# A change to a kernel

A Trainium2 kernel in Tile. Each change is traced through the code before it is run; then its result is given, and at the end why.

## The inputs

From the reference program:

~~~python
D_MODEL = 2048
BATCH = 1
SEQ = 256
DEPTH = 1
DEC_BATCH = 8
DEC_SEQ = 4
PAST_LEN = 2048
PAGE_SIZE = 128
D_CONV = D_MODEL // 2
CONV_A_WIDTH = 3
N_HEADS = 8
HEAD_DIM = 128
D_GDN = N_HEADS * HEAD_DIM
GDN_CONV_WIDTH = 4
CHUNK = 64
D_FF = 4 * D_MODEL
ALPHA = (2 * DEPTH) ** 0.25
BETA_INIT = (8 * DEPTH) ** -0.25
LN_EPS = 1e-5
NORM_EPS = 1e-6
SPLITS = (D_CONV, D_CONV, D_CONV, D_GDN, D_GDN, D_GDN, D_GDN, N_HEADS, N_HEADS, D_MODEL, D_MODEL)
D_PROJ = sum(SPLITS)
kernel_name = 'hybrid_shortconv_gdn_deepnorm_step'
_drawn_inputs = setup_inputs
def setup_inputs(seed: int = 0) -> dict:
    key = jax.random.key(seed)
    ks = jax.random.split(key, 24)
    f32 = jnp.float32
    nrm = lambda k, shape, s: jax.random.normal(k, shape, f32) * s
    col_scale = jnp.concatenate([
        jnp.ones((2 * D_CONV,), f32), jnp.full((D_CONV,), BETA_INIT, f32),
        jnp.ones((2 * D_GDN,), f32), jnp.full((D_GDN,), BETA_INIT, f32),
        jnp.ones((D_GDN + 2 * N_HEADS + 2 * D_MODEL,), f32)])
    dt = jnp.exp(jax.random.uniform(ks[5], (DEPTH, N_HEADS), f32, np.log(1e-3), np.log(1e-1)))
    return {
        'x_prompt': nrm(ks[0], (BATCH, SEQ, D_MODEL), 1.0),
        'x_sample': nrm(ks[1], (DEC_BATCH, DEC_SEQ, D_MODEL), 1.0),
        'state_conv_a': nrm(ks[2], (DEPTH, DEC_BATCH, CONV_A_WIDTH - 1, D_CONV), 1.0),
        'state_gdn_conv': nrm(ks[3], (DEPTH, DEC_BATCH, GDN_CONV_WIDTH - 1, 3 * D_GDN), 1.0),
        'state_gdn': nrm(ks[4], (DEPTH, DEC_BATCH, N_HEADS, HEAD_DIM, HEAD_DIM), 0.1),
        'w_in': nrm(ks[6], (DEPTH, D_MODEL, D_PROJ), D_MODEL ** -0.5) * col_scale,
        'conv_a_w': nrm(ks[7], (DEPTH, CONV_A_WIDTH, D_CONV), CONV_A_WIDTH ** -0.5),
        'gdn_conv_w': nrm(ks[8], (DEPTH, GDN_CONV_WIDTH, 3 * D_GDN), GDN_CONV_WIDTH ** -0.5),
        'a_log': jnp.log(jax.random.uniform(ks[9], (DEPTH, N_HEADS), f32, 1.0, 16.0)),
        'dt_bias': dt + jnp.log(-jnp.expm1(-dt)),
        'gdn_norm_w': 1.0 + nrm(ks[10], (DEPTH, HEAD_DIM), 0.02),
        'w_a_out': nrm(ks[11], (DEPTH, D_CONV, D_MODEL), BETA_INIT * D_CONV ** -0.5),
        'w_b_out': nrm(ks[12], (DEPTH, D_GDN, D_MODEL), BETA_INIT * D_GDN ** -0.5),
        'w_o': nrm(ks[13], (DEPTH, D_MODEL, D_MODEL), BETA_INIT * D_MODEL ** -0.5),
        'ln1_g': 1.0 + nrm(ks[14], (DEPTH, D_MODEL), 0.02),
        'ln1_b': nrm(ks[15], (DEPTH, D_MODEL), 0.02),
        'w_up': nrm(ks[16], (DEPTH, D_MODEL, D_FF), BETA_INIT * D_MODEL ** -0.5),
        'w_down': nrm(ks[17], (DEPTH, D_FF, D_MODEL), BETA_INIT * D_FF ** -0.5),
        'ln2_g': 1.0 + nrm(ks[18], (DEPTH, D_MODEL), 0.02),
        'ln2_b': nrm(ks[19], (DEPTH, D_MODEL), 0.02),
    }
def setup_inputs(seed=0):
    import zlib
    import numpy as np
    out = dict(_drawn_inputs(seed))
    spreads = {}
    factors = {'gdn_norm_w': 32.5, 'ln1_g': 7.372, 'ln1_b': 7.294, 'ln2_g': 8.091, 'ln2_b': 8.28}
    for name, (base, spread) in spreads.items():
        noise = np.random.default_rng([zlib.crc32(name.encode()), seed]).standard_normal(out[name].shape)
        drawn = base * np.exp(spread * noise) if base else spread * noise
        out[name] = __import__('jax').numpy.asarray(drawn.astype(out[name].dtype))
    for name, factor in factors.items():
        out[name] = (out[name] * factor).astype(out[name].dtype)
    return out
~~~

## The kernel

This version passes the check below. Parts that the changes do not touch are left out, as marked.

~~~python
from contextlib import ExitStack
import numpy as np
import concourse.bass as bass
import concourse.tile as tile
from concourse import mybir
from concourse._compat import with_exitstack
F32 = mybir.dt.float32
F32R = mybir.dt.float32r
I32 = mybir.dt.int32
AF = mybir.ActivationFunctionType
ALU = mybir.AluOpType
PSUM = bass.MemoryType.PSUM
P = 128
# ... lines 14 to 19 left out
H = 8
# ... lines 21 to 52 left out
    same = k // 4 == m // 4
# ... lines 54 to 89 left out
def hybrid_kernel(ctx: ExitStack, tc: tile.TileContext, A):
# ... lines 91 to 101 left out
    def nm(s):
        counter[0] += 1
        return f"{s}{counter[0]}"
    def gtile():
        n = nm("g")
        return gp.tile([P, 512], F32, tag="g", name=n)
    def bc(ap, n):
        sh = list(ap.shape)
        return ap.unsqueeze(len(sh)).to_broadcast(sh + [n])
    def bmid(ap, n):
        sh = list(ap.shape)
        return ap.unsqueeze(1).to_broadcast([sh[0], n] + sh[1:])
    act, dve, pe, gps, sp = nc.scalar, nc.vector, nc.tensor, nc.gpsimd, nc.sync
    def tt(out, a, b, op):
        dve.tensor_tensor(out=out, in0=a, in1=b, op=op)
    def stt(out, a, s, b, o0, o1):
        dve.scalar_tensor_tensor(out=out, in0=a, scalar=s, in1=b, op0=o0, op1=o1)
    MUL, ADD, SUB, MIN, MAX = ALU.mult, ALU.add, ALU.subtract, ALU.min, ALU.max
# ... lines 120 to 131 left out
    def load(i):
        if i >= len(blocks):
            return
        gi, r0, k0, _, _ = blocks[i]
        t = wp.tile([P, KB, GW], F32, tag="raw", name=nm("raw"))
# ... lines 137 to 140 left out
    def split_hi(i, step=KB):
        if i < len(blocks):
            his[i] = wp.tile([P, KB, GW], F32R, tag="hi", name=nm("hi"))
            for k in range(0, KB, step):
                act.copy(his[i][:, k:k + step], raw[i][:, k:k + step])
    def split_lo(i, step=KB):
        if i < len(blocks):
            los[i] = wp.tile([P, KB, GW], F32R, tag="lo", name=nm("lo"))
# ... lines 149 to 151 left out
    def matmuls(i):
        gi, r0, k0, first, last = blocks[i]
        if first:
            gi["ps"] = acp.tile([P, 2, 512], F32, tag="acc", name=nm("acc"))
# ... lines 156 to 161 left out
        for k in range(kb):
            for t in range(gi["cols"] // P):
# ... lines 164 to 167 left out
                st = first and k == 0
# ... lines 169 to 181 left out
    ao0 = ap_.tile([P, 2, H, NT], F32, tag="ao", name="ao0").rearrange("p a h t -> p (a h t)")
# ... lines 183 to 189 left out
    def msk(n):
        a, b = CI_AT[n]
        return ci[:, a:b]
# ... lines 193 to 205 left out
    gd = {}
    acts_x = lambda: (xh, xl)
    hooks = {}
    def conv_evac(sec, G, p):
        def piece(t):
            hh = 2 * p + t
            ti = sec * 8 + 4 * G + hh
            tl = {}
            def f(ps):
                gpool = gd["pool"]
                w1 = gpool.tile([P, 640], F32, tag="w1", name=nm("w1"), bufs=2)
# ... lines 217 to 219 left out
                gps.memset(pad[:, 0:3], 0.0)
                gps.tensor_copy(sm[:, :, 0:3], hw[:, ti, 0:24].rearrange("p (b j) -> p b j", j=3))
# ... lines 222 to 227 left out
                gps.tensor_copy(stB[:, ti, :].rearrange("p (g j) -> p g j", j=3),
                                pad[:, 256:319].rearrange("p (g s) -> p g s", s=7)[:, :, 0:3])
            def f2(ps):
                cv = tl["cv"]
                cs = cv[:, 259:315].rearrange("p (b s) -> p b s", s=7)[:, :, 0:4]
                if sec == 2:
                    act.activation(gd["v", G][:, hh // 2, :, hh % 2, :],
                                   cv[:, 0:NP_].rearrange("p (c x) -> p c x", c=4), AF.Silu)
                    act.activation(gd["vs", G][:, hh], cs, AF.Silu)
                else:
                    side_ = hh % 2 if sec == 1 else 1 - hh % 2
                    act.activation(gd["kq", G][:, hh, :, side_, :],
                                   cv[:, 0:NP_].rearrange("p (c x) -> p c x", c=4), AF.Silu)
                    act.activation(gd["kqs", G][:, 1 - sec, hh], cs, AF.Silu)
# ... lines 242 to 248 left out
    for G in range(2):
        mark["kqv", G] = len(blocks)
        for sec, c0 in ((1, C_K), (0, C_Q), (2, C_V)):
            for p in range(2):
                add_group(w_in, c0 + 512 * G + GW * p, 0, KT, acts_x, conv_evac(sec, G, p))
        mark["kqv_end", G] = len(blocks)
    def h_evac(p):
        def f(ps):
            hs = gd["pool"].tile([P, 2, NT], F32, tag="hs", name=nm("hs"))
            act.copy(hs, ps[:, :, 0:NT])
            gd["hs"] = hs
        return [f]
    def gc_evac(p):
        def f(ps):
            pool_ = gd["pool"]
            pc, cc = (pool_.tile([P, 640], F32, tag="w1", name=nm("w1"), bufs=2).rearrange("p (t c) -> p t c", t=2)
                      for _ in range(2))
            gd["pc"], gd["cc"] = pc, cc
            hs = gd["hs"]
            gps.memset(pc[:, :, 0:2], 0.0)
            tt(pc[:, :, 2:258], ps[:, :, 0:NP_], hs[:, :, 0:NP_], MUL)
            for t in range(2):
                sm = pc[:, t, 258:306].rearrange("p (b s) -> p b s", s=6)
                gps.tensor_copy(sm[:, :, 0:2], hwa[:, 2 * p + t, 0:16].rearrange("p (b j) -> p b j", j=2))
                tt(sm[:, :, 2:6], ps[:, t, NP_:NT].rearrange("p (b s) -> p b s", s=4),
                   hs[:, t, NP_:NT].rearrange("p (b s) -> p b s", s=4), MUL)
        def f2(ps):
            pc, cc = gd["pc"], gd["cc"]
            for t in range(2):
# ... lines 278 to 282 left out
                gps.tensor_copy(stA[:, ti, :].rearrange("p (g j) -> p g j", j=2),
                                pc[:, t, 256:310].rearrange("p (g s) -> p g s", s=6)[:, :, 0:2])
        return [f, f2]
    def gb_evac(p):
        def f(ps):
            cc = gd["cc"]
            tt(gd["ao"][:, 0, 2 * p:2 * p + 2, 0:NP_], ps[:, :, 0:NP_], cc[:, :, 0:NP_], MUL)
            for t in range(2):
                tt(gd["ao"][:, 0, 2 * p + t, NP_:NT].rearrange("p (b s) -> p b s", s=4),
# ... lines 292 to 299 left out
    def z_evac(p):
        def f(ps):
            sz = gd["pool"].tile([P, 2, NT], F32, tag="hs", name=nm("sz"))
            act.activation(sz, ps[:, :, 0:NT], AF.Silu)
            o = gd["ao"][:, 1, 2 * p:2 * p + 2, :]
# ... lines 305 to 310 left out
    def sig_evac(ps):
        sg = ph["pool"].tile([P, 2, NT], F32, tag="sg", name=nm("sg"), bufs=2)
# ... lines 313 to 318 left out
    def yb_evac(p):
        def f(ps):
# ... lines 321 to 324 left out
            t = ph["pool"].tile([P, 2, NT], F32, tag="yt", name=nm("yt"), bufs=2)
# ... lines 326 to 336 left out
    def wo_evac(p):
        q = slice(2 * p, 2 * p + 2)
        def resid(ps):
            pl = ph["pool"]
            if p == 0:
                ph["dl"] = pl.tile([P, KT, NX], F32R, tag="R3", name="dl")
                ph["dh"] = pl.tile([P, KT, NX], F32R, tag="R4", name="dh")
                t = ap_.tile([P, 2, H, NT], F32, tag="ao", name="lns").rearrange("p a h t -> p (a h) t")
# ... lines 345 to 350 left out
            ph["s"] = pl.tile([P, 2, NT], F32, tag="yt", name=nm("s"), bufs=2)
# ... lines 352 to 354 left out
            if p:
                tt(dd, dd, bmid(ph["c"], 2), SUB)
        def shift(ps):
            cps = gtile()
# ... lines 359 to 361 left out
            tt(dd, dd, bmid(ph["c"], 2), SUB)
        def scaled(ps):
            dd, qa, da = ph["s"], ph["qa"], ph["da"]
            sd = ph["pool"].tile([P, 2, NT], F32, tag="sg", name=nm("sd"), bufs=2)
# ... lines 366 to 370 left out
        def sums(ps):
# ... lines 372 to 375 left out
            else:
                s2 = ph["pool"].tile([P, 2, NT], F32, tag="sg", name=nm("sq"), bufs=2)
# ... lines 378 to 393 left out
    def norms(ps):
        qa, da = ph["qa"], ph["da"]
        s1, s2 = gtile(), gtile()
# ... lines 397 to 407 left out
    def residual1(p):
        tl = {}
        def f():
            _, _, av, nb = ph["ln"]
            q = slice(2 * p, 2 * p + 2)
            t = ph["pool"].tile([P, 2, NT], F32, tag="yt", name=nm("x1"), bufs=2)
            tt(t, ph["dh"][:, q, 0:NT], ph["dl"][:, q, 0:NT], ADD)
            tt(t, t, bmid(av, 2), MUL)
# ... lines 416 to 427 left out
    def up_evac(c, p):
        tl = {}
        def f(ps):
            pl = ph["pool"]
            _, _, av, nb = ph["ln"]
            if p == 0:
                ph["hh"] = xp.tile([P, KT, NT], F32R, tag="XH", name=nm("hh"))
                ph["hl"] = xp.tile([P, KT, NT], F32R, tag="XL", name=nm("hl"))
            s = slice(2 * p, 2 * p + 2)
            r = pl.tile([P, 2, NT], F32, tag="sg", name=nm("r"), bufs=2)
            q = pl.tile([P, 2, NT], F32, tag="yt", name=nm("r2"), bufs=2)
            w = pl.tile([P, 2, 2], F32, tag="w2", name=nm("w2"), bufs=2)
            act.copy(w, ps[:, :, NT:NX])
            tt(q, ps[:, :, 0:NT], bmid(av, 2), MUL)
# ... lines 442 to 451 left out
    def down_evac(c, p):
# ... lines 453 to 455 left out
        if c == 3:
# ... lines 457 to 459 left out
            def rest(ps):
                for g in hold:
                    for _ in g:
# ... lines 463 to 470 left out
    def collect(ps):
# ... lines 472 to 477 left out
        act.copy(R[:, 1, :, 3:5], bc(ones[:, 0:2], 2))
        act.mul(R[:, 1, :, 5], ones[:, 0:2], 0.0)
    def tail_consts():
# ... lines 481 to 484 left out
        gps.dma_start(ph["g2"][:, 1024:D], A["ln2_g"][:, 1024:D].to_broadcast([P, D - 1024]))
        gps.dma_start(ph["b0"], A["ln2_b"][:, 1024:1536].to_broadcast([P, 512]))
        gps.dma_start(ph["late"], A["cf"][:, NL:])
        for j in range(4):
            for t, n in (("gs", "ln2_g"), ("bs", "ln2_b")):
                row = A[n].rearrange("o (k j f) -> o k j f", j=4, f=P)[:, :, j, :]
                gps.dma_start(ph[t][32 * j:32 * j + 32, :].rearrange("p (k f) -> p k f", k=4),
                              row.to_broadcast([32, 4, P]))
    def tail_tiles():
        pl = ph["pool"]
        g4 = pl.tile([P, D + 512], F32R, tag="R4", name="g4")
        ph["m5"], ph["st5"] = g4[0:6, 0:D], g4[0:6, D:D + 512]
        r5 = pl.tile([P, KT * NX], F32, tag="R3", name="r5")
# ... lines 498 to 504 left out
        sp.dma_start(r5[0:3, 0:D], A["ln2_g"].to_broadcast([3, D]))
        sp.dma_start(r5[3:6, 0:D], A["ln2_b"].to_broadcast([3, D]))
        sp.dma_start(ph["g2f"], A["ln2_g"][:, 0:1024].rearrange("o (k p) -> p (o k)", p=P))
        gps.memset(ph["fin"][:, :, 0], 15.0 * P)
# ... lines 509 to 516 left out
    def turned(k, record=None):
        if k == 0:
            ph["Y"] = ap_.tile([P, 2, D], F32, tag="ao", name="Y")
        a, Y = ph["acc"], ph["Y"]
        gv = gtile()[:, 0:256].rearrange("p (b c) -> p b c", b=2)
# ... lines 522 to 525 left out
        def scaled():
            c = slice(P * k, P * k + P)
            tt(Y[:, :, c], gv, bmid(ph["g2"][:, c], 2), MUL)
# ... lines 529 to 534 left out
    def sample_tile(w):
# ... lines 536 to 539 left out
        g2 = gtile()[:, 0:P]
# ... lines 541 to 552 left out
    def final(ps):
# ... lines 554 to 567 left out
        def widen(n, b):
            if n not in wide:
                wide[n] = acp.tile([P, 2, 512], F32, tag="acc", name=nm("acc"))
# ... lines 571 to 577 left out
        act.copy(R[:, 0, :, 3:5], bc(sd, 2))
        m = mv[:, :, 0]
        dve.tensor_scalar(out=R[:, 0, :, 0:2], in0=bc(m, 2), scalar1=-1.0, scalar2=None, op0=MUL)
# ... lines 581 to 584 left out
        pr = [gtile() for _ in range(2)]
        def rows_of(s_):
            for b in range(2):
                pe.transpose(pr[s_][0:6, b * P:b * P + P], R[:, s_, b, :].bitcast(F32), ident)
            act.copy(ph["st5"][:, 256 * s_:256 * s_ + 256], pr[s_][0:6, 0:256])
        rows_of(0)
        stt(r, m, -1.0, rs, MUL, MUL)
        stt(R[:, 1, :, 0:2], bc(m, 2), -1.0, bc(rs, 2), MUL, MUL)
# ... lines 593 to 610 left out
        def rank_tile(b, n):
            t = gtile()
            rank(t, 1, b, n, True)
            return t
        pq = gtile()
        pe.matmul(pq[:, 0:2], cst("quart"), mq, start=True, stop=True)
# ... lines 617 to 620 left out
        tt(dv, mq[:, 0:1], pq[:, 0:1], SUB)
        tt(dv, dv, dv, MUL)
        dve.tensor_copy(me, pq[:, 0:2])
# ... lines 624 to 626 left out
        pq2 = gtile()
# ... lines 628 to 635 left out
        gps.tensor_tensor(out=ph["gs"], in0=ph["gs"], in1=ph["bs"], op=ADD)
        act.mul(Ys, Ys, qs)
        gps.tensor_tensor(out=Ys, in0=Ys, in1=ph["gs"], op=ADD)
# ... lines 639 to 665 left out
    def busy(n):
        wps = gtile()
        for _ in range(n):
# ... lines 669 to 684 left out
    gps.tensor_copy(tx.tile([P, 1], F32, name="seen"), xr[1][:, 1, 511:512])
    for g in range(4):
        c, c2 = slice(768 * g, 768 * g + 768), slice(256 * g, 256 * g + 256)
        gps.dma_start(hwr[28 * g:28 * g + 24, :], A["state_gdn_conv"][0].rearrange("b j c -> (b j) c")[:, c])
        gps.dma_start(hwr[28 * g + 24:28 * g + 28, :], A["gdn_conv_w"][0][:, c])
        gps.dma_start(har[19 * g:19 * g + 16, :], A["state_conv_a"][0].rearrange("b j c -> (b j) c")[:, c2])
        gps.dma_start(har[19 * g + 16:19 * g + 19, :], A["conv_a_w"][0][:, c2])
    lnr = tx.tile([33, P], F32, name="lnr")
    gps.memset(epsc[:, 0:1], LN_EPS)
    gps.memset(epsc[:, 1:2], NORM_EPS)
    gps.memset(epsc[:, 2:3], 1.28e-10)
    def x_tile(k):
        i, kk = k // 4, k % 4
        g = gtile()
# ... lines 699 to 703 left out
    def hist_tiles():
        g = gtile()
        for u in range(4):
            pe.transpose(g[:, u * 112:u * 112 + 112], hwr[:, u * P:(u + 1) * P], ident[0:112, 0:112])
        g2 = gtile()
# ... lines 709 to 718 left out
    G_ = {}
    def gates():
        wba = gd["pool"].tile([P, KT, 32], F32R, tag="S0", name="wba")
        act.copy(wba[:, :, 0:16], wbar)
        tt(wba[:, :, 16:32], wbar, wba[:, :, 0:16], SUB)
        for _ in range(3):
            yield
        gb = gtile()
# ... lines 727 to 733 left out
        ba = gd["pool"].tile([P, 2, NT], F32, tag="hs", name="ba")[0:32, 0, :]
        act.copy(ba, gb[0:32, 0:NT])
        yield
        gt = gtile()
# ... lines 738 to 751 left out
        tt(u, bs[:, :, 8:16], bmid(arow[:, 1, :], 3), ADD)
# ... lines 753 to 756 left out
        stt(e, w, 1.0, e, SUB, SUB)
        act.activation(w, w, AF.Ln)
        tt(w, w, e, SUB)
        stt(w, u, 0.0, w, MAX, ADD)
        stt(g, w, -1.0, bmid(ea, 3), MUL, MUL)
        g2 = cp.tile([P, 2, 8, 2], F32, name="g2")
        tt(g2, bc(g[:, 0:2, :], 2), cst("hmask").unsqueeze(1).unsqueeze(1).to_broadcast([P, 2, 8, 2]), MUL)
        gm = cp.tile([P, 8, 8], F32, name="gm")
        tt(gm, bmid(g[:, 2, :], 8), bc(cst("bm3"), 8), MUL)
        for _ in range(3):
            yield
        q = gtile()
        gp_ = g[:, 0:2, :]
        pe.matmul(q[:, 0:16], cst("lcum"), gp_, start=True, stop=True)
        pe.matmul(q[:, 16:32], cst("lrem"), gp_, start=True, stop=True)
        pe.matmul(q[:, 32:64], ones, g2.rearrange("p a b c -> p (a b c)"), start=True, stop=True)
        pe.matmul(q[:, 64:128], ones, gm.rearrange("p a b -> p (a b)"), start=True, stop=True)
        pe.matmul(q[:, 128:136], cst("lcums"), g[:, 2, :], start=True, stop=True)
        pe.matmul(q[:, 136:144], cst("lrems"), g[:, 2, :], start=True, stop=True)
        pe.matmul(q[:, 144:160], cst("lsp"), be[:, 2, :, :], start=True, stop=True)
        ge = cp.tile([P, 96], F32, name="gexp")
        qt = cp.tile([P, 6, 2, 8], F32, name="qt")
        act.activation(qt[:, 0:2], q[:, 0:32].rearrange("p (q b h) -> p q b h", q=2, b=2), AF.Exp)
        act.activation(ge, q[:, 32:128], AF.Exp)
        act.mul(qt[:, 2], q[:, 0:16].rearrange("p (b h) -> p b h", b=2), -1.0)
        act.mul(qt[:, 3], qt[:, 0], -1.0)
        act.copy(qt[:, 4:6], be[:, 0:2].rearrange("p b q h -> p q b h"))
        gpt = cp.tile([P, 6, 4, 4], F32, name="gpt")
        gsw = cp.tile([P, 4, 4], F32, name="gsw")
        qv = qt.rearrange("p q b (r a) -> p a q b r", a=2)
        gv = gpt.rearrange("p q (b s) r -> p s q b r", s=2)
        gw = gsw.rearrange("p (b s) r -> p s b r", s=2)
        for half in range(2):
            src = slice(64 * half, 64 * half + 64)
            for par in range(2):
                gps.tensor_copy(gv[64 * par:64 * par + 64, half], qv[src, par])
                gps.tensor_copy(gw[64 - 64 * par:128 - 64 * par, half], qv[src, par, 0])
        srep = cp.tile([P, 2, 8], F32, name="srep")
        act.activation(srep[:, 0], q[:, 136:144], AF.Exp)
        act.copy(srep[:, 1], q[:, 144:152])
        s4 = cp.tile([P, 4, 8], F32, name="s4")
        s1 = cp.tile([P, 4, 2], F32, name="s1")
        tt(s4, q[:, 128:160].rearrange("p (q h) -> p q h", h=8), bmid(cst("sel"), 4), MUL)
        dve.tensor_reduce(out=s1.rearrange("p a b -> p (a b)"), in_=s4.rearrange("p q (g h) -> p (q g) h", h=4),
                          axis=mybir.AxisListType.X, op=ADD)
        sx = cp.tile([P, 4, 2], F32, name="sx")
        act.activation(sx[:, 0:2, :], s1[:, 0:2, :], AF.Exp)
        dve.tensor_scalar(out=sx[:, 2, :], in0=sx[:, 0, :], scalar1=-1.0, scalar2=None, op0=MUL)
        dve.tensor_scalar(out=sx[:, 3, :], in0=s1[:, 0, :], scalar1=-1.0, scalar2=None, op0=MUL)
        G_.update(srep=srep, eg=gpt[:, 0], kd=gpt[:, 1], ngc=gpt[:, 2], neg=gpt[:, 3], beta=gpt[:, 4], g=gpt[:, 5], egs=gsw,
                  egl=ge[:, 0:32].rearrange("p (b h c) -> p b h c", b=2, c=2),
                  egls=ge[:, 32:96].rearrange("p (b h) -> p b h", b=8),
                  s_g=s1[:, 3, :], s_beta=s1[:, 2, :], s_eg=sx[:, 0, :], s_kd=sx[:, 1, :],
                  s_neg=sx[:, 2, :], s_ngc=sx[:, 3, :])
        yield
    def four(ap):
        return ap.rearrange("p (h t) -> p h t", h=4).unsqueeze(2).to_broadcast([P, 4, 4, 32])
    def gdn(G):
        pl = gd["pool"]
        hs = slice(4 * G, 4 * G + 4)
        pr = slice(2 * G, 2 * G + 2)
        kq, kqs, vf, vfs = gd["kq", G], gd["kqs", G], gd["v", G], gd["vs", G]
        S0 = pl.tile([P, 4, 8, P], F32, tag="S0", name=nm("S0"))
        for hh in range(4):
            gps.dma_start(S0[:, hh], A["state_gdn"][0, :, 4 * G + hh].rearrange("b d e -> d b e"))
        def T(shape, tag):
            return pl.tile(shape, F32, tag=tag, name=nm(tag))
        def qc(ap):
            return ap.rearrange("p c r -> p (c r)")
        b4 = T([P, 1152], "b4")
        Es, Ts, Xs, nMs, aTs, Us, vs, vns, junk2 = (b4[:, P * u:P * u + P] for u in range(9))
        kqm = b4.rearrange("p (a x) -> p a x", a=2)
        sqr = T([P, 1024], "vmh")
# ... lines 830 to 846 stand in the diff
            for hh in range(4):
                pe.transpose(kv[:, hh, :], kq[:, hh, c].rearrange("p s x -> p (s x)"), ident)
# ... lines 849 to 855 stand in the diff
        tt(gl, bc(G_["g"][:, :, pr], 64),
           cst("lc").unsqueeze(1).unsqueeze(1).to_broadcast([P, 4, 2, 64]), MUL)
        ssv = ss[:, 0:16].rearrange("p (a c r) -> p a c r", a=2, c=4)
        for par in range(2):
            act.copy(ssv[rows[par], 0], red[rows[par], :, par::2])
            act.copy(ssv[rows[par], 1], red[rows[par], :, 1 - par::2])
        sp2 = gtile()
        pe.transpose(sp2[:, 0:128], kst, ident)
        pe.transpose(sp2[:, 128:256], qst, ident)
        gps.tensor_copy(wide, four(kst))
        yield
        ktr = gtile()
        for hh in range(4):
            pe.transpose(ktr[:, hh * P:hh * P + P], rep4[:, hh * P:hh * P + P], ident)
        kr = T([P, 4, P], "kr")
        for u in range(2):
            act.activation(junk, sp2[:, u * P:u * P + P], AF.Square, accum_out=ss[:, 16 + u:17 + u])
        act.copy(kr, ktr.rearrange("p (h d) -> p h d", h=4))
        act.activation(sqr[:, 0:512], ktr, AF.Square)
        dve.tensor_reduce(out=ss[:, 18:22], in_=sqr[:, 0:512].rearrange("p (h d) -> p h d", h=4),
                          axis=mybir.AxisListType.X, op=ADD)
        yield
        glf = gl.rearrange("p c r x -> p (c r x)")
        glx = pl.tile([P, 2, 512], F32R, tag="vml", name=nm("glx"))
        act.copy(glx[:, 0], glf)
        tt(glx[:, 1], glf, glx[:, 0], SUB)
        yield
        yield
        gr = gtile()
        for u in range(2):
            pe.matmul(gr, hmr, glx[:, u], start=(u == 0), stop=(u == 1))
        nr = T([P, 22], "nr")
        rn = T([P, 22], "rn")
# ... lines 889 to 899 stand in the diff
        srk, snk = rn[:, 16:17], nr[:, 16:17]
        tt(rsc, G_["srep"][:, :, hs], bmid(rn[:, 18:22], 2), MUL)
        tt(sc[:, 1:2], G_["s_beta"][:, G:G + 1], srk, MUL)
        stt(sc[:, 2:3], sc[:, 1:2], -1.0, srk, MUL, MUL)
        E = T([P, 4, 2, 64], "E")
        tt(E, gr.rearrange("p (c r x) -> p c r x", c=4, r=2), bc(G_["ngc"][:, :, pr], 64), ADD)
        Ef = E.rearrange("p c r x -> p (c r) x")
        tt(Ef, Ef, bmid(cst("mbias"), 8), ADD)
# ... lines 908 to 914 stand in the diff
            for hh in range(4):
                par = hh % 2
# ... lines 917 to 923 stand in the diff
        U = T([P, 8, 64], "U")
# ... lines 925 to 934 stand in the diff
        u8 = sqr[:, 64:128].rearrange("p (q j) -> p q j", q=8)
        t8 = sqr[:, 128:192].rearrange("p (q j) -> p q j", q=8)
        i8 = cst("i8")
        tt(Tm, nM, bmid(cst("mask8"), 8), MUL)
        dve.tensor_reduce(out=n8, in_=Tm.rearrange("p q (b j) -> p q j b", b=8), axis=mybir.AxisListType.X, op=ADD)
        tt(n8, n8, bmid(cst("i8u"), 8), MUL)
        tt(n8, n8, bmid(i8, 8), ADD)
        tt(X.rearrange("p q (k j) -> p q k j", k=8), n8.unsqueeze(2).to_broadcast([P, 8, 8, 8]),
           i8.unsqueeze(1).unsqueeze(3).to_broadcast([P, 8, 8, 8]), MUL)
        Xf = X.rearrange("p q c -> p (q c)")
        mx = pl.tile([P, 2, 512], F32R, tag="vml", name=nm("mx"))
        kso = T([P, 2, P], "kso")
        pk = gtile()
        def spread_kq(p):
            for par in range(2):
                for u in range(2):
                    gps.tensor_copy(kqm[:, par, 32 * u:32 * u + 544].rearrange("p (b x) -> p b x", x=68)[:, :, 0:4],
                                    kqs[:, u, 2 * p + par])
        def states_of(p):
            o = pk[:, p * P:p * P + P]
            for b in range(8):
                for par in range(2):
                    pe.matmul(o[rows[par]], kqm[:, par, 64 * b:64 * b + 64], S0[:, 2 * p + par, b, :],
                              start=(b == 0), stop=(b == 7))
            for par in range(2):
# ... lines 960 to 970 stand in the diff
        gps.tensor_tensor(out=mx[:, 1], in0=Xf, in1=mx[:, 0], op=SUB)
        yield
        yield
        n88 = gtile()
        for u in range(2):
            pe.matmul(n88, bo8, mx[:, u], start=(u == 0), stop=(u == 1))
        nb = n88.rearrange("p (q k j) -> p q k j", q=8, k=8)
        dve.tensor_copy(u8, bmid(i8, 8))
        for j in range(1, 8):
            tt(t8[:, :, 0:j + 1], u8[:, :, 0:j + 1], nb[:, :, 0:j + 1, j], MUL)
            dve.tensor_reduce(out=u8[:, :, j], in_=t8[:, :, 0:j + 1], axis=mybir.AxisListType.X, op=ADD)
# ... lines 982 to 1006 stand in the diff
            gps.tensor_tensor(out=S0[:, hh], in0=S0[:, hh], in1=bc(G_["egls"][:, :, 4 * G + hh], P), op=MUL)
        kr3 = pl.tile([P, 4, P], F32R, tag="kr3", name=nm("kr3"))
        def lows(out, src, side_):
            hi = pl.tile([P, 4, P], F32R, tag="gl", name=nm("hi4"))
            act.copy(hi, src)
            stt(out, hi, cst("nlow")[:, side_:side_ + 1], src, MUL, ADD)
        def sample():
            sp1 = gtile()
            pe.matmul(sp1[:, 0:128], kst, kst, start=True, stop=True)
            pe.matmul(sp1[:, 128:256], kst, qst, start=True, stop=True)
            pe.matmul(sp1[:, 256:384], G_["s_g"][:, G:G + 1].to_broadcast([P, P]), cst("l4"), start=True, stop=True)
            pe.transpose(sp1[:, 384:512], vfs.rearrange("p h b t -> p (h b t)"), ident)
            stt(Es, sp1[:, 256:384], G_["s_ngc"][:, G:G + 1], cst("mbias4"), ADD, ADD)
            act.activation(Es, Es, AF.Exp)
            act.mul(vs, sp1[:, 384:512], snk)
            gps.tensor_tensor(out=kr, in0=kr, in1=bc(rsc[:, 0], P), op=MUL)
            stt(nMs, sp1[:, 0:128], sc[:, 2:3], Es, MUL, MUL)
            stt(aTs, sp1[:, 128:256], srk, Es, MUL, MUL)
            tt(Us, nMs, cst("mask1s"), MUL)
            tt(Us, Us, ident, ADD)
            dve.transpose(out=Ts, in_=Us)
            yield
            yield
            for hh in range(2):
                decay(hh)
            pxs = gtile()
            pe.matmul(pxs[:, 0:P], nMs, Ts, start=True, stop=True)
            act.copy(Xs, pxs[:, 0:P])
            stt(vs, kso[:, 0, :], G_["s_neg"][:, G:G + 1], vs, MUL, ADD)
            act.mul(osm, kso[:, 1, :], G_["s_eg"][:, G:G + 1])
            yield
            for hh in range(2, 4):
                decay(hh)
            pqs = gtile()
            pe.matmul(pqs[:, 0:P], Xs, Us, start=True, stop=True)
            dve.copy_predicated(Us, msk("s"), pqs[:, 0:P])
            lows(kr3, kr, 0)
            yield
            act.copy(wide, four(Us))
            yield
            pv_ = gtile()
            pe.matmul(pv_[:, 0:P], Us, vs, start=True, stop=True)
            act.mul(vns, pv_[:, 0:P], sc[:, 1:2])
            vtr = gtile()
            for hh in range(4):
# ... lines 1052 to 1058 stand in the diff
            pe.matmul(po[:, 0:P], aTs, vns, start=True, stop=True)
            tt(osm, osm, po[:, 0:P], ADD)
            done.append(1)
            vm = {}
            def spread(hh):
                if hh < 4:
                    vm[hh] = pl.tile([P, 8, P], F32R, tag=("vmh", "vml")[hh % 2], name=nm("vm"))
                    gps.tensor_tensor(out=vm[hh], in0=bmid(v3[:, hh], 8), in1=bc(cst("bmask"), P), op=MUL)
            spread(0)
            yield
            for hh in range(4):
                spread(hh + 1)
                if hh:
                    store(hh - 1)
                yield
                for j in range(2):
                    pn = gtile()
                    pe.matmul(pn, kr3[:, hh], vm[hh][:, 4 * j:4 * j + 4, :], start=True, stop=True)
                    sv = S0[:, hh, 4 * j:4 * j + 4, :]
                    tt(sv, sv, pn.rearrange("p (b e) -> p b e", b=4), ADD)
            yield
            store(3)
        def store(hh):
            gps.dma_start(A["new_gdn_sample"][0, :, 4 * G + hh].rearrange("b d e -> d b e"), S0[:, hh])
        while cur[0] < mark["kqv_end", G] + 3:
            yield
        aux.append(sample())
        v = T([P, 4, 2, P], "v")
        for u in range(2):
            vt = gtile()
            for w in range(4):
                pe.transpose(vt[:, w * P:(w + 1) * P], vf[:, w % 2, 2 * u + w // 2].rearrange("p a x -> p (a x)"), ident)
            tt(v[:, 2 * u:2 * u + 2].rearrange("p c r x -> p (c r) x"), vt.rearrange("p (q x) -> p q x", q=4),
               bc(nr[:, 4 * u:4 * u + 4], P), MUL)
        yield
        S = T([P, 4, P], "E")
        o = T([P, 4, 2, P], "xt")
        for c in range(4):
            blk, half = c // 2, c % 2
            if c:
                p1 = gtile().rearrange("p (h x) -> p h x", h=4)
                for hh in range(4):
                    pe.matmul(p1[:, hh, :], kq[:, hh, c].rearrange("p s x -> p (s x)"), S[:, hh, :],
                              start=True, stop=True)
                for hh in range(4):
                    r = rows[hh % 2]
                    stt(v[r, c, hh // 2, :], p1[r, hh, :], G_["neg"][r, c, 2 * G + hh // 2:2 * G + hh // 2 + 1],
                        v[r, c, hh // 2, :], MUL, ADD)
                for par in range(2):
                    r = rows[1 - par]
                    tt(o[r, c], p1[r, par::2, :], bc(G_["egs"][r, c, pr], P), MUL)
# ... lines 1110 to 1136 stand in the diff
                yield
        gps.dma_start(A["new_gdn_prompt"][0, 0, hs].rearrange("h d e -> d h e"), S)
        while not done:
            yield
        so = T([P, 9], "so")
        of = o.rearrange("p c r x -> p (c r) x")
        for q in range(8):
            act.activation(junk2, of[:, q, :], AF.Square, accum_out=so[:, q:q + 1])
        act.activation(junk2, osm, AF.Square, accum_out=so[:, 8:9])
        yield
        sq9 = T([P, 9], "sq9")
        act.mul(sq9[:, 0:8], ss[:, 8:16], 1.28e-4)
        act.mul(sq9[:, 8:9], ss[:, 17:18], 1.28e-4)
        stt(so, so, 1.0 / P, sq9, MUL, ADD)
        act.activation(so, so, AF.Sqrt, bias=epsc[:, 2:3])
        dve.reciprocal(out=so, in_=so)
        tt(of, of, bc(so[:, 0:8], P), MUL)
        act.mul(osm, osm, so[:, 8:9])
        yield
        yield
        for u in range(2):
            pt = gtile()
            for w in range(4):
                pe.transpose(pt[:, w * P:(w + 1) * P], of[:, 4 * u + w, :], ident)
            pv = pt.rearrange("p (c r s x) -> p s c r x", c=2, r=2, s=2)
            for par in range(2):
                act.copy(gd["ao"][:, 1, 4 * G + par:4 * G + 4:2, P * u:P * u + P].rearrange("p r (c x) -> p c r x", c=2),
                         pv[:, 1 - par])
        yield
        pt = gtile()
        pe.transpose(pt[:, 0:P], osm, ident)
        act.copy(gd["ao"][:, 1, hs, NP_:NT], pt[:, 0:P].rearrange("p (h t) -> p h t", h=4))
        yield
    def states():
        while cur[0] < mark["z"]:
            yield
        tags = ["gl", "vmh", "vml"]
        for src, n, npr, ntl, prompt, sample in (
                (stB, 27, 3, 24, A["new_gdn_conv_prompt"][0, 0], A["new_gdn_conv_sample"][0]),
                (stA, 18, 2, 8, A["new_conv_a_prompt"][0, 0], A["new_conv_a_sample"][0])):
            for q0 in range(0, ntl // 4, 4):
                nq = min(4, ntl // 4 - q0)
                pt = gtile()
                st = gd["pool"].tile([P, 512], F32, tag=tags.pop(), name=nm("st"))
                for q in range(nq):
                    t = 4 * (q0 + q)
                    pe.transpose(pt[0:4 * n, q * P:(q + 1) * P], src[:, t:t + 4, :].rearrange("p t r -> p (t r)"),
                                 ident)
                act.copy(st[0:4 * n, 0:nq * P], pt[0:4 * n, 0:nq * P])
                for u in range(4):
                    so = st[n * u:n * u + n, 0:nq * P].rearrange("r (q c) -> r q c", c=P)
                    for dst, r in ((prompt, slice(0, npr)), (sample.rearrange("b j c -> (b j) c"), slice(npr, n))):
                        d = dst.rearrange("r (q u c) -> r q u c", u=4, c=P)
                        gps.dma_start(d[:, q0:q0 + nq, u, :], so[r])
                yield
    def side():
        yield from gates()
        for G in range(2):
            while cur[0] < mark["kqv", G] + 20 or aux:
                yield
            yield from gdn(G)
        aux.append(states())
    cur = [0]
    aux = []
    his[0] = wp.tile([P, KB, GW], F32R, tag="hi", name=nm("hi"))
    los[0] = wp.tile([P, KB, GW], F32R, tag="lo", name=nm("lo"))
    t = raw.pop(0)
    hl0 = his[0], los[0]
    def first_split(k):
        act.copy(hl0[0][:, k], t[:, k])
        tt(hl0[1][:, k], t[:, k], hl0[0][:, k], SUB)
    def split_part(i, h):
        if not h:
            his[i] = wp.tile([P, KB, GW], F32R, tag="hi", name=nm("hi"))
            los[i] = wp.tile([P, KB, GW], F32R, tag="lo", name=nm("lo"))
        k = slice(2 * h, 2 * h + 2)
        act.copy(his[i][:, k], raw[i][:, k])
        tt(los[i][:, k], raw[i][:, k], his[i][:, k], SUB)
        if h:
            raw.pop(i)
    def X(k):
        return lambda: x_tile(k)
    def S(i, h):
        return lambda: split_part(i, h)
    def F(k):
        return lambda: first_split(k)
    for k in range(KB):
        x_tile(k)
    busy(6)
    for k in range(KB):
        first_split(k)
    plan = [[[], [], [X(4)], [X(5)], [X(6), S(1, 0)], [X(7), S(1, 1)]],
            [[X(8)], [X(9)], [X(10)], [X(11)], [S(2, 0)], [S(2, 1)]],
            [[X(12)], [X(13)], [X(14)], [X(15)], [S(3, 0)], [S(3, 1)]]]
    for i in range(3):
        fill.extend(plan[i])
        matmuls(i)
        if i == 0:
            load(4)
            sp.dma_start(lnr[0:16, :], A["ln1_g"].rearrange("o (k p) -> (o k) p", p=P))
            sp.dma_start(lnr[16:32, :], A["ln1_b"].rearrange("o (k p) -> (o k) p", p=P))
            sp.dma_start(lnr[32:33, :], A["gdn_norm_w"])
        load(i + 5)
        if i == 0:
            sp.dma_start(wbar, w_in[:, C_BA:C_BA + 16].rearrange("(k p) c -> p k c", p=P))
            sp.dma_start(cfe, A["cf"][:, NE:NL])
        if i == 1:
            sp.dma_start(cf[:, 128:], A["cf"][:, 128:NE])
            sp.dma_start(ci, A["ci"])
            sp.dma_start(arow[:, 0, :], A["a_log"].to_broadcast([P, 8]))
            sp.dma_start(arow[:, 1, :], A["dt_bias"].to_broadcast([P, 8]))
# ... lines 1248 to 1256 left out
    for i in range(3, len(blocks)):
        cur[0] = i
        split_hi(i + AHEAD)
        if i == 4:
# ... lines 1261 to 1264 left out
            gd["pool"] = gpool
            for G in range(2):
                gd["kq", G] = gpool.tile([P, 4, 4, 2, 64], F32, tag="kq", name=f"kq{G}", bufs=2)
                gd["kqs", G] = gpool.tile([P, 2, 4, 8, 4], F32, tag="kqs", name=f"kqs{G}", bufs=2)
                gd["v", G] = gpool.tile([P, 2, 4, 2, 64], F32, tag="vf", name=f"vf{G}")
                gd["vs", G] = gpool.tile([P, 4, 8, 4], F32, tag="vfs", name=f"vfs{G}")
        if i > 5 and sgen:
            if i == mark["merge"]:
                for _ in sgen:
# ... lines 1274 to 1279 left out
            if i == mark["conv"] + 1:
                gd["ao"] = ap_.tile([P, 2, H, NT], F32, tag="ao", name="ao")
# ... lines 1282 to 1284 left out
        if i == mark["merge"]:
            gcm.__exit__(None, None, None)
            p3 = pool("p3")
            ph["pool"] = p3
            r1 = p3.tile([P, KT, NT], F32R, tag="R1", name="ahl")
            r4 = p3.tile([P, KT, NX], F32R, tag="R4", name="ohl")
            ph["mg"] = p3.tile([P, KT, NX], F32, tag="R3", name="mg")[:, :, 0:NT]
            def halves(key, r, src):
                for q in range(2):
                    s = slice(4 * q, 4 * q + 4)
                    s8 = slice(8 + 4 * q, 12 + 4 * q)
                    act.copy(r[:, s, 0:NT], src[:, s, :])
                    tt(r[:, s8, 0:NT], src[:, s, :], r[:, s, 0:NT], SUB)
                ph[key + "h"], ph[key + "l"] = r[:, 0:8, :], r[:, 8:16, :]
            halves("a", r1, gd["ao"][:, 0])
            at(i + 9, lambda: halves("o", r4, gd["ao"][:, 1]))
# ... lines 1301 to 1332 left out
~~~

## The check

Each version is built for the chip and then run in the instruction-level simulator with its race detector on. The run must end, and the outputs must be finite and agree with the reference within bounds. A version can fail by a data race, a semaphore race, a deadlock, NaN or inf, wrong values, a read of memory that it has not written, or a refusal by the build. The simulator fills memory that was never written with NaN and refuses most reads of bytes that still belong to an earlier tile. Tile gives a tile its slot at its first write; tiles of one tag take their slots in the order in which the code first writes them, while other ready work may be reordered; a deadlock over slots is found when the kernel is built.

## Change 1, to the kernel above

~~~diff
--- before.py
+++ after.py
@@ -830,17 +830,18 @@
         rep4 = sqr[:, 512:1024]
         junk = sqr[:, 192:320]
         wide = rep4.rearrange("p (h q t) -> p h q t", h=4, q=4)
-        U128 = T([P, 8, P], "U128")
-        aT = T([P, 8, P], "aT")
+        aT = T([P, 8, 64], "aT")
+        turn = T([P, 4, 64], "turn")
         gps.memset(kqm, 0.0)
-        for z in (U128, aT):
-            gps.memset(z, 0.0)
         gl = T([P, 4, 2, 64], "gl")
         ss = T([P, 22], "ss")
         red = T([P, 4, 4], "red")
         kdec = T([P, 4, 2, P], "kdec")
         kst, qst = (kqs[:, u].rearrange("p h b t -> p (h b t)") for u in range(2))
         rows = (slice(0, 64), slice(64, 128))
+        def other(out, src):
+            for par in range(2):
+                gps.tensor_copy(out[rows[1 - par]], src[rows[par]])
         for c in range(4):
             kt = gtile()
             kv = kt.rearrange("p (h c) -> p h c", h=4)
@@ -849,7 +850,8 @@
             s2 = sqr[:, 512 * (c % 2):512 * (c % 2) + 512].rearrange("p (h c) -> p h c", h=4)
             act.activation(s2, kv, AF.Square)
             for par in range(2):
-                act.copy(kdec[rows[par], c], kv[rows[par], par::2, :])
+                act.copy(kdec[rows[par], c, 0], kv[rows[par], par, :])
+                act.copy(kdec[rows[1 - par], c, 1], kv[rows[par], 2 + par, :])
             dve.tensor_reduce(out=red[:, c, :], in_=s2, axis=mybir.AxisListType.X, op=ADD)
             if c % 2:
                 yield
@@ -889,11 +891,14 @@
         act.activation(nr, ss, AF.Sqrt, bias=epsc[:, 1:2])
         dve.reciprocal(out=rn, in_=nr)
         rk = rn[:, 0:8].rearrange("p (c r) -> p c r", c=4)
-        kdr = T([P, 4, 2], "kdr")
-        brk = T([P, 4, 2], "brk")
+        kdb = T([P, 2, 4, 2], "kdb")
+        kbt = T([P, 2, 4, 2], "kbt")
+        kdr, brk = kdb[:, 0], kdb[:, 1]
         nbr = T([P, 4, 2], "nbr")
         tt(kdr, G_["kd"][:, :, pr], rk, MUL)
         tt(brk, G_["beta"][:, :, pr], rk, MUL)
+        gps.tensor_copy(kbt[:, :, :, 0], kdb[:, :, :, 0])
+        other(kbt[:, :, :, 1], kdb[:, :, :, 1])
         stt(nbr, brk, -1.0, rk, MUL, MUL)
         sc = T([P, 4], "sc")
         rsc = T([P, 2, 4], "rsc")
@@ -908,7 +913,7 @@
         yield
         act.activation(Ef, Ef, AF.Exp)
         kdf = kdec.rearrange("p c r x -> p (c r) x")
-        tt(kdf, kdf, bc(qc(kdr), P), MUL)
+        tt(kdf, kdf, bc(qc(kbt[:, 0]), P), MUL)
         yield
         kkp, kqp = gtile(), gtile()
         for c in range(4):
@@ -917,7 +922,7 @@
                 q = (c * 2 + hh // 2) * 64
                 ks_ = kq[:, hh, c, par, :]
                 pe.matmul(kkp[rows[par], q:q + 64], ks_, ks_, start=True, stop=True)
-                pe.matmul(kqp[rows[par], q:q + 64], ks_, kq[:, hh, c, 1 - par, :], start=True, stop=True)
+                pe.matmul(kqp[rows[par ^ hh // 2], q:q + 64], ks_, kq[:, hh, c, 1 - par, :], start=True, stop=True)
         nM = T([P, 8, 64], "gl")
         xt = T([P, 2, 8, 64], "xt")
         X, Tm = xt[:, 0], xt[:, 1]
@@ -925,10 +930,11 @@
         tt(nM, Ef, bc(qc(nbr), 64), MUL)
         tt(nM, kkp.rearrange("p (q c) -> p q c", c=64), nM, MUL)
         tt(Ef, Ef, bc(rn[:, 0:8], 64), MUL)
-        for par in range(2):
-            tt(aT[rows[par], :, 64 - 64 * par:128 - 64 * par],
-               kqp[rows[par]].rearrange("p (q c) -> p q c", c=64), Ef[rows[par]], MUL)
-        yield
+        other(turn, Ef[:, 1::2])
+        kq8 = kqp.rearrange("p (q c) -> p q c", c=64)
+        tt(aT[:, 0::2], kq8[:, 0::2], Ef[:, 0::2], MUL)
+        yield
+        tt(aT[:, 1::2], kq8[:, 1::2], turn, MUL)
         yield
         Uf, Tf = U.rearrange("p q c -> p (q c)"), Tm.rearrange("p q c -> p (q c)")
         n8 = sqr[:, 0:64].rearrange("p (q j) -> p q j", q=8)
@@ -960,11 +966,17 @@
                 hh = 2 * p + par
                 for u in range(2):
                     act.copy(kso[32 * hh:32 * hh + 32, u, :], o[64 * par + 32 * u:64 * par + 32 * u + 32, :])
-        def pairs(out, a, b):
+        def first(out, a, b):
             for q in range(8):
                 for par in range(2):
                     r = rows[par]
-                    pe.matmul(out[r, q * 64:q * 64 + 64], a[r, q, :], b[r, q, :], start=True, stop=True)
+                    pe.matmul(out[rows[par ^ q % 2], q * 64:q * 64 + 64], a[r, q, :], b[r, q, :], start=True, stop=True)
+        def second(out, a, b, bo):
+            for q in range(8):
+                for par in range(2):
+                    r = rows[par ^ q % 2]
+                    pe.matmul(out[rows[par], q * 64:q * 64 + 64], a[r, q, :], bo[r, q // 2, :] if q % 2 else b[r, q, :],
+                              start=True, stop=True)
         yield
         spread_kq(0)
         act.copy(mx[:, 0], Xf)
@@ -982,25 +994,25 @@
         tt(U.rearrange("p q (b j) -> p q b j", b=8), u8.unsqueeze(2).to_broadcast([P, 8, 8, 8]),
            cst("mask8").rearrange("p (b j) -> p b j", b=8).unsqueeze(1).to_broadcast([P, 8, 8, 8]), MUL)
         dve.transpose(out=Tf, in_=Uf)
+        other(turn, U[:, 1::2])
         for _ in range(3):
             yield
         for s in (8, 16, 32):
             px = gtile()
-            pairs(px, nM, Tm)
+            first(px, nM, Tm)
             act.copy(X, px.rearrange("p (q c) -> p q c", c=64))
             yield
             pq = gtile()
-            pairs(pq, X, U)
+            second(pq, X, U, turn)
             dve.copy_predicated(U, bmid(msk(s), 8), pq.rearrange("p (q c) -> p q c", c=64))
             if s < 32:
                 dve.transpose(out=Tf, in_=Uf)
+                other(turn, U[:, 1::2])
             if s < 32:
                 states_of(s // 16)
             if s < 16:
                 spread_kq(1)
             yield
-        for par in range(2):
-            act.copy(U128[rows[par], :, 64 * par:64 * par + 64], U[rows[par]])
         osm = T([P, P], "osm")
         done = []
         def decay(hh):
@@ -1052,7 +1064,7 @@
                 pe.matmul(vtr[:, hh * P:hh * P + P], rep4[:, hh * P:hh * P + P], vs, start=True, stop=True)
             vr = sqr[:, 0:512].rearrange("p (h d) -> p h d", h=4)
             tt(vr, vtr.rearrange("p (h d) -> p h d", h=4), bc(rsc[:, 1], P), MUL)
-            v3 = pl.tile([P, 4, P], F32R, tag="U", name=nm("v3"))
+            v3 = pl.tile([P, 4, P], F32R, tag="v3", name=nm("v3"))
             lows(v3, vr, 1)
             yield
             po = gtile()
@@ -1110,27 +1122,33 @@
                 yield
             p2 = gtile()
             for p in range(2):
-                pe.matmul(p2[:, p * P:(p + 1) * P], U128[:, 2 * c + p, :], v[:, c, p, :], start=True, stop=True)
-            tt(v[:, c], p2[:, 0:256].rearrange("p (r x) -> p r x", r=2), bc(brk[:, c, :], P), MUL)
+                for par in range(2):
+                    r = rows[par]
+                    pe.matmul(p2[rows[par ^ p], p * P:(p + 1) * P], U[r, 2 * c + p, :], v[r, c, p, :],
+                              start=True, stop=True)
+            tt(v[:, c], p2[:, 0:256].rearrange("p (r x) -> p r x", r=2), bc(kbt[:, 1, c, :], P), MUL)
             yield
             if c == 0 or G == 0:
                 yield
             p3, p4 = [gtile()[:, 0:256].rearrange("p (h c) -> p h c", h=2) for _ in range(2)], gtile()
-            for hh in range(4):
-                r = rows[hh % 2]
-                pe.matmul(p3[hh % 2][:, hh // 2, :], kdec[r, c, hh // 2, :], v[r, c, hh // 2, :],
-                          start=True, stop=True)
             for p in range(2):
-                pe.matmul(p4[:, p * P:(p + 1) * P], aT[:, 2 * c + p, :], v[:, c, p, :], start=True, stop=True)
+                for b in range(2):
+                    r = rows[b]
+                    pe.matmul(p3[b][:, p, :], kdec[r, c, p, :], v[r, c, p, :], start=True, stop=True)
+            for p in range(2):
+                for b in range(2):
+                    r = rows[b]
+                    pe.matmul(p4[rows[1 - (b ^ p)], p * P:(p + 1) * P], aT[r, 2 * c + p, :], v[r, c, p, :],
+                              start=True, stop=True)
             p4v = p4[:, 0:256].rearrange("p (r x) -> p r x", r=2)
             if c == 0:
-                for par in range(2):
-                    act.copy(S[:, par::2, :], p3[par])
+                act.copy(S[:, 0::3, :], p3[0])
+                act.copy(S[:, 1:3, :][:, ::-1, :], p3[1])
                 act.copy(o[:, c], p4v)
             else:
                 for hh in range(4):
                     stt(S[:, hh, :], S[:, hh, :], G_["egl"][:, blk, 4 * G + hh, half:half + 1],
-                        p3[hh % 2][:, hh // 2, :], MUL, ADD)
+                        p3[hh % 2 ^ hh // 2][:, hh // 2, :], MUL, ADD)
                 tt(o[:, c], o[:, c], p4v, ADD)
             yield
             if G == 0:
~~~

### Trace

1. The hunks, in order.
 - `gdn` head: tag `U128` goes, `aT` shrinks to [P,8,64], a tag `turn` [P,4,64] appears, two memsets go, and `other` is defined (GpSimd copies between partition halves).
 - `kdec` fill: pair 1 goes to the opposite rows.
 - `kdb`, `kbt`: `kdr` and `brk` become views, and `kbt` is a turned copy.
 - `kdf` scaling uses `kbt[:, 0]`.
 - `kqp`: output rows become `rows[par ^ hh // 2]`.
 - `aT` is built in two multiplies with `turn`.
 - `pairs` becomes `first` and `second`; `turn` is refilled from `U`; the `U128` copies go.
 - `v3` takes its own tag.
 - Chunk loop: `p2`, `p3`, `p4` are rewritten over 64-row operands, and the first state is copied as `S[:, 0::3, :]` and `S[:, 1:3, :][:, ::-1, :]`.

2. Space per partition: `U128` returns 4096 B and `aT` 2048 B. `turn` takes 1024 B, `v3` 2048 B, and `kdb`/`kbt` a few dozen net. The sum falls by nearly 3 KiB, so no space question arises.

3. Were the removed memsets needed? Old `aT` and `U128` were block padded and contracted over 128 rows, so zeros had to fill the unused blocks. The new matmuls contract over `rows[b]` alone. `aT[:, 0::2]` and `aT[:, 1::2]` write every element, and `kqp` is written on all partitions: for p=0 rows 0 and 1, for p=1 rows 1 and 0. Nothing unwritten is read.

4. Is `v3` in its own tag necessary? `U` is now read by `pe.matmul(p2[...], U[r, 2 * c + p, :], ...)` up to c=3, while `sample()` writes `v3` concurrently. With tag `U` the two would have competed for the slot; with tag `v3` they do not. `S` still takes tag `E`, and the last printed read of `Ef` precedes it. This closes.

5. Which head sits where in `kdec`? The k of head hh is placed at `side_ = hh % 2`, so `kv[rows[par], 2 + par, :]` is the k of head 2+par, now copied to rows 1-par. Hence `kdec[:, c, 0]` has head b in rows b, and `kdec[:, c, 1]` has head 2+(1-b) in rows b. A ScalarE copy between partition starts also appears as `act.copy(kso[32 * hh:...], o[64 * par + 32 * u:...])`. The scale `kbt[:, 0]` has column 0 straight and column 1 turned by `other`, which matches. `kbt` is filled after `kdr` and `brk` are, from the same tile `kdb`.

6. `aT`: odd q of `kqp` holds head 2+par in rows 1-par. `other(turn, Ef[:, 1::2])` comes after `tt(Ef, Ef, bc(rn...))` and moves head 2+par to rows 1-par as [P,4,64]. The product has matching heads. GpSimd touches only SBUF here.

7. `first`, `second`, trip s=8. For q=0 all is in place. For q=1, par=0, `first` reads rows 0 of `nM` and `Tm`, and writes rows 1 of `px`. `second` then uses r = rows 1 of `X` and `turn[r, 0]`, which is `U[rows 0, 1]`, and writes rows 0. The result is X.T @ U for one head, back in its home rows. q=7 uses `turn[r, 3]`, from `U[:, 7]`. After s=8 and s=16 `turn` is refilled after the predicated copy; s=32 also refills it, and no printed line then reads it. This closes.

8. Do the crossed outputs share a PSUM bank between row tiles? In `first`, q=0, par=1 goes from rows 64-127 to output rows 64-127, and q=1, par=0 goes from rows 0-63 to output rows 64-127 of the same `px`. That is one bank and the same quadrants from two row tiles. `p2` and `p4` do likewise: in `p4` (p=0, b=1) and (p=1, b=0) both write rows 0-63. The Trainium skill (PSUM) says that different row tiles cannot access one bank at the same time, and that such writes raise a collision on the chip. Queue order alone does not separate them. The old `pairs` used different quadrants per row tile, so it proves nothing here. This is a real exposure; whether the simulator models overlap inside TensorE is not shown by any printed line.

9. `p2`, `v`: for p=1, rows par of `U` and `v` give output rows 1-par. The scaling `kbt[:, 1, c, :]` has column 1 turned. So after it `v[:, c, 0]` holds head b in rows b, and `v[:, c, 1]` holds head 3-b in rows b. That agrees with `kdec` and `aT`.

10. `p4`: p=0, b=0 is head 0 to rows 1; p=1, b=0 is head 3 to rows 0; p=1, b=1 is head 2 to rows 1. `o` wants head parity par in rows 1-par: heads 0 and 2 in rows 1, head 3 in rows 0. This agrees.

11. `p3`: `p3[b][:, p, :]` comes from rows b of pair p. p3[0] = (head 0, head 3). p3[1] = (head 1, head 2), since for p=1, b=1 rows 1 hold head 3-1 = 2. For c ≥ 1 the code reads `p3[hh % 2 ^ hh // 2][:, hh // 2, :]`: hh=1 gives p3[1][:,0], hh=2 gives p3[1][:,1], hh=3 gives p3[0][:,1]. All are correct.

12. At c=0, `act.copy(S[:, 0::3, :], p3[0])` fills heads 0 and 3 in order. `act.copy(S[:, 1:3, :][:, ::-1, :], p3[1])` names the destination in the order head 2, head 1. So `S[:, 2]` receives head 1's k-v product and `S[:, 1]` receives head 2's. Is there another reversal that cancels it? The trips c=1, 2, 3 read `S[:, hh, :]` with `kq[:, hh, c]` and add `p3` in the straight order of step 11, so none does. At c=1 heads 1 and 2 correct `v` with each other's state and add each other's q·S to `o`. `new_gdn_prompt` is stored from this `S` with `h d e`. Both G=0 and G=1 run it, on every schedule.

13. Can the reversed view be refused? A step of -1 is an ordinary element step along the free dimension, and the Trainium skill (VectorE) names step ±1 as an access form. The partition dimension is untouched, so no stated rule forbids it.

14. Weighing. The swap of heads 1 and 2 in the first chunk state is certain. It leaves finite numbers, and its error is as large as the state terms themselves, in both the stored prompt state and the attention output. The shared bank between row tiles in step 8 could be reported earlier as a conflict, but only if the detector models it. A slot cycle or an unwritten read was not found. The forecast is wrong values, with a PSUM bank conflict second.

Verdict before the run: it gives wrong values (chance of passing: 4 in 100).

### Result

The version failed with a data race.

~~~text
PsumBankConflict: PSUM bank conflict (core 0): PE WRITE(g206_1903) and the earlier PE WRITE(g206_1903) both use PSUM bank 7, partitions 64-95, and nothing orders them: the earlier instruction is PE instruction #1059 and engine PE is only synchronized with PE instructions through #985. PSUM collision: two Tensor Engine matmuls from different row tiles (stationary operands at SBUF partitions 64 and 0, tiling mode 64x64) write the same PSUM bank quadrant (partitions 64-127 and 64-127) without ordering. The PE array runs different row tiles of one tiling mode concurrently; on trn2 this is NRT error 1004 (PSUM_COLLISION) at 4 or more fp32 columns per matmul and silently wrong sums at 1-2 columns.
Prior Instruction I-1905 :  PE Matmult out=[dt.float32@g206_1903_set+32768:[[512, 64], [1, 64]]] in=[dt.float32@xt170_1568_set+66048:[[1024, 64], [1, 64]], dt.float32@gl169_1567_set+32768:[[512, 64], [1, 64]]] start_tensor_calc=True stop_tensor_calc=True tile_size=(64, 64) tile_position=(64, 64) 
Current Instruction I-1906 :  PE Matmult out=[dt.float32@g206_1903_set+32832:[[512, 64], [1, 64]]] in=[dt.float32@xt170_1568_set+576:[[1024, 64], [1, 64]], dt.float32@gl169_1567_set+64:[[512, 64], [1, 64]]] start_tensor_calc=True stop_tensor_calc=True tile_size=(64, 64) tile_position=(0, 64) 
~~~

## Trying a fix

Step 8 found it: g206 is `px` in `first`. I-1905 (q=0, par=1, position (64, 64)) and I-1906 (q=1, par=0, position (0, 64)) both write bank 7, partitions 64-127. `second`, `p2` and `p4` repeat the slip; step 12's reversed `S` copy remains too.

~~~diff
--- before.py
+++ after.py
@@ -971,11 +971,12 @@
                 for par in range(2):
                     r = rows[par]
-                    pe.matmul(out[rows[par ^ q % 2], q * 64:q * 64 + 64], a[r, q, :], b[r, q, :], start=True, stop=True)
+                    pe.matmul(out[q % 2][rows[par ^ q % 2], q * 64:q * 64 + 64], a[r, q, :], b[r, q, :],
+                              start=True, stop=True)
         def second(out, a, b, bo):
             for q in range(8):
                 for par in range(2):
                     r = rows[par ^ q % 2]
-                    pe.matmul(out[rows[par], q * 64:q * 64 + 64], a[r, q, :], bo[r, q // 2, :] if q % 2 else b[r, q, :],
-                              start=True, stop=True)
+                    pe.matmul(out[q % 2][rows[par], q * 64:q * 64 + 64], a[r, q, :],
+                              bo[r, q // 2, :] if q % 2 else b[r, q, :], start=True, stop=True)
         yield
         spread_kq(0)
@@ -999,11 +1000,14 @@
             yield
         for s in (8, 16, 32):
-            px = gtile()
+            px = [gtile() for _ in range(2)]
             first(px, nM, Tm)
-            act.copy(X, px.rearrange("p (q c) -> p q c", c=64))
-            yield
-            pq = gtile()
+            for j in range(2):
+                act.copy(X[:, j::2], px[j].rearrange("p (q c) -> p q c", c=64)[:, j::2])
+            yield
+            pq = [gtile() for _ in range(2)]
             second(pq, X, U, turn)
-            dve.copy_predicated(U, bmid(msk(s), 8), pq.rearrange("p (q c) -> p q c", c=64))
+            for j in range(2):
+                dve.copy_predicated(U[:, j::2], bmid(msk(s), 4),
+                                    pq[j].rearrange("p (q c) -> p q c", c=64)[:, j::2])
             if s < 32:
                 dve.transpose(out=Tf, in_=Uf)
@@ -1121,34 +1125,38 @@
                     tt(o[r, c], p1[r, par::2, :], bc(G_["egs"][r, c, pr], P), MUL)
                 yield
-            p2 = gtile()
+            p2 = [gtile() for _ in range(2)]
             for p in range(2):
                 for par in range(2):
                     r = rows[par]
-                    pe.matmul(p2[rows[par ^ p], p * P:(p + 1) * P], U[r, 2 * c + p, :], v[r, c, p, :],
+                    pe.matmul(p2[p][rows[par ^ p], 0:P], U[r, 2 * c + p, :], v[r, c, p, :],
                               start=True, stop=True)
-            tt(v[:, c], p2[:, 0:256].rearrange("p (r x) -> p r x", r=2), bc(kbt[:, 1, c, :], P), MUL)
+            for p in range(2):
+                tt(v[:, c, p, :], p2[p][:, 0:P], kbt[:, 1, c, p:p + 1].to_broadcast([P, P]), MUL)
             yield
             if c == 0 or G == 0:
                 yield
-            p3, p4 = [gtile()[:, 0:256].rearrange("p (h c) -> p h c", h=2) for _ in range(2)], gtile()
+            p3 = [gtile()[:, 0:256].rearrange("p (h c) -> p h c", h=2) for _ in range(2)]
             for p in range(2):
                 for b in range(2):
                     r = rows[b]
                     pe.matmul(p3[b][:, p, :], kdec[r, c, p, :], v[r, c, p, :], start=True, stop=True)
-            for p in range(2):
-                for b in range(2):
-                    r = rows[b]
-                    pe.matmul(p4[rows[1 - (b ^ p)], p * P:(p + 1) * P], aT[r, 2 * c + p, :], v[r, c, p, :],
-                              start=True, stop=True)
-            p4v = p4[:, 0:256].rearrange("p (r x) -> p r x", r=2)
             if c == 0:
                 act.copy(S[:, 0::3, :], p3[0])
-                act.copy(S[:, 1:3, :][:, ::-1, :], p3[1])
-                act.copy(o[:, c], p4v)
+                act.copy(S[:, 1:3, :], p3[1])
             else:
                 for hh in range(4):
                     stt(S[:, hh, :], S[:, hh, :], G_["egl"][:, blk, 4 * G + hh, half:half + 1],
                         p3[hh % 2 ^ hh // 2][:, hh // 2, :], MUL, ADD)
-                tt(o[:, c], o[:, c], p4v, ADD)
+            p4 = [gtile() for _ in range(2)]
+            for p in range(2):
+                for b in range(2):
+                    r = rows[b]
+                    pe.matmul(p4[p][rows[1 - (b ^ p)], 0:P], aT[r, 2 * c + p, :], v[r, c, p, :],
+                              start=True, stop=True)
+            for p in range(2):
+                if c == 0:
+                    act.copy(o[:, c, p, :], p4[p][:, 0:P])
+                else:
+                    tt(o[:, c, p, :], o[:, c, p, :], p4[p][:, 0:P], ADD)
             yield
             if G == 0:
~~~

Each bank now holds one parity of q or one p, so its two row tiles write opposite 64-partition halves. The straight `S` copy restores heads 1 and 2. The new risk is slots of tag `g`: `px`, `pq`, `p2` and `p4` take two each. No more than two of these pairs' tiles must be live together, besides `pk`. A deadlock or another hidden fault remains possible but unlikely. Chance of passing: 84 in 100.

The patched version passed the check.

The pass confirms the cure: `px`, `pq`, `p2` and `p4` each hold crossed products in a bank of their own, and the slots of tag `g` sufficed; how many there are stands in lines left out. The patched version was not run on a chip. The 64-row operands stay. Given up is one evacuation per product, now two. The straight `S` copy passed with the rest and was not tested alone.

## Why change 1 failed

The message and the PSUM page of the Trainium skill decide it: different row tiles of one tiling mode may not write one bank × quadrant unordered. Before the change, `out[r, ...]` in `pairs` kept row tile and output quadrants equal, and the old `p2` and `p4` contracted over all 128 rows, so there was no second row tile. A chip would be harmed: the page measured error 1004 at 4 or more fp32 columns per matmul, and the narrowest of these write 64.

The trace in hindsight. Step 8 found the exact pair and cited the rule. Step 14 went wrong: "only if the detector models it" discounted a stated rule whose breach the check lists as a failure. Its "could be reported earlier" was right, since `first` runs before any chunk writes `S`; yet it ranked the swap first.

Step 7's "s=32 also refills it" is false: `other(turn, U[:, 1::2])` stands under `if s < 32:`. Nothing follows from that.

Step 13 takes the slice's -1 for the element step. The view reverses the head dimension of `S`, so its step is -128 elements, and the ±1 that the step cites is a condition on the innermost dimension for a faster mode. Nothing follows from that either.

Step 12's swap holds on recount: `p3[1]` is heads 1, 2, and `S[:, 1:3, :][:, ::-1, :]` names heads 2, 1. Its effect was never run by itself, because the first run stopped at the conflict. The patched version's `act.copy(S[:, 1:3, :], p3[1])` puts each head home. Steps 9 to 11 stand.

To carry over. When a change makes matmuls contract over fewer than 128 rows, or moves the output of such matmuls, list row tile, tiling mode, bank and output quadrants for all the matmuls that write one bank, not only neighbouring ones; two row tiles of one tiling mode must not share a bank × quadrant without ordering, since queue order does not separate them. Rank such a breach by when it is first issued.
